# Loading the last sixteen w_out weight units in two halves, with matching finer waits on the scalar and tensor engines

A Trainium2 kernel in raw Bass, reviewed for correctness before it was run.

## The reference

~~~python
import math
import jax, jax.numpy as jnp
from jax import lax
import numpy as np
D_MODEL = 2048
BATCH = 1
SEQ = 512
DEPTH = 1
HEAD_DIM = D_MODEL // 16
A_HEADS = 6
A_KV_HEADS = 2
A_GROUP = A_HEADS // A_KV_HEADS
A_WINDOW = 128
B_HEADS = 6
B_PATTERNS = ((128, 1), (512, 4), (2048, 16))
M_HEADS = 4
MEM_LEN = 256
BLOCK = 128
REL_BUCKETS = 32
REL_MAX_EXACT = 16
REL_MAX_DISTANCE = 2048
D_FF = 5632
CONV_WIDTH = 3
EPS = 1e-6
NEG = -1e30
A_Q = A_HEADS * HEAD_DIM
A_KV = A_KV_HEADS * HEAD_DIM
B_W = B_HEADS * HEAD_DIM
M_W = M_HEADS * HEAD_DIM
MIX_WIDTH = A_Q + B_W + M_W
IN_COLS = A_Q + 2 * A_KV + 3 * B_W + M_W
REL_HEADS = A_HEADS + B_HEADS
kernel_name = "hybrid_swa_sink_dilated_mem_convffn"
def rms_norm(x, g):
    xf = x.astype(jnp.float32)
    y = xf * lax.rsqrt(jnp.mean(xf * xf, axis=-1, keepdims=True) + EPS)
    return (y * g.astype(jnp.float32)).astype(x.dtype)
def rel_bucket(dist):
    n = jnp.maximum(dist, 0)
    nf = jnp.maximum(n, 1).astype(jnp.float32)
    large = REL_MAX_EXACT + (jnp.log(nf / REL_MAX_EXACT)
                             / math.log(REL_MAX_DISTANCE / REL_MAX_EXACT)
                             * (REL_BUCKETS - REL_MAX_EXACT)).astype(jnp.int32)
    large = jnp.minimum(large, REL_BUCKETS - 1)
    return jnp.where(n < REL_MAX_EXACT, n, large)
def rel_bias_block(table, dilation, n_kv, n_group):
    rel = jnp.arange(BLOCK)[:, None] + BLOCK - jnp.arange(2 * BLOCK)[None, :]
    b = table[rel_bucket(rel * dilation)]
    return jnp.moveaxis(b, -1, 0).reshape(n_kv, n_group, BLOCK, 2 * BLOCK).astype(jnp.float32)
def banded_attention(q, k, v, bias, max_dist, sink=None):
    N, L, KV, G, Dh = q.shape
    nb = L // BLOCK
    qb = q.reshape(N, nb, BLOCK, KV, G, Dh)
    def two_blocks(t):
        tb = t.reshape(N, nb, BLOCK, KV, Dh)
        prev = jnp.pad(tb, ((0, 0), (1, 0), (0, 0), (0, 0), (0, 0)))[:, :-1]
        return jnp.concatenate([prev, tb], axis=2)
    kb, vb = two_blocks(k), two_blocks(v)
    s = jnp.einsum('nbqhgd,nbkhd->nbhgqk', qb, kb,
                   preferred_element_type=jnp.float32) * (Dh ** -0.5)
    rel = jnp.arange(BLOCK)[:, None] + BLOCK - jnp.arange(2 * BLOCK)[None, :]
    key_pos = jnp.arange(nb)[:, None] * BLOCK + jnp.arange(2 * BLOCK)[None, :] - BLOCK
    valid = ((rel >= 0) & (rel <= max_dist))[None] & (key_pos >= 0)[:, None, :]
    s = jnp.where(valid[None, :, None, None], s + bias[None, None], NEG)
    m = jnp.max(s, axis=-1)
    if sink is not None:
        sk = sink.astype(jnp.float32).reshape(KV, G)[None, None, :, :, None]
        m = jnp.maximum(m, sk)
    p = jnp.exp(s - m[..., None])
    den = jnp.sum(p, axis=-1)
    if sink is not None:
        den = den + jnp.exp(sk - m)
    o = jnp.einsum('nbhgqk,nbkhd->nbqhgd', p.astype(v.dtype), vb,
                   preferred_element_type=jnp.float32)
    o = o / jnp.transpose(den, (0, 1, 4, 2, 3))[..., None]
    lse = jnp.transpose(m + jnp.log(den), (0, 1, 4, 2, 3))
    return o.reshape(N, L, KV, G, Dh), lse.reshape(N, L, KV, G)
def mixer_a(q, k, v, sinks, bias_a):
    Bn, S = q.shape[:2]
    qg = q.reshape(Bn, S, A_KV_HEADS, A_GROUP, HEAD_DIM)
    o, _ = banded_attention(qg, k, v, bias_a, A_WINDOW - 1, sinks)
    return o.reshape(Bn, S, A_Q).astype(q.dtype)
def mixer_b(q, k, v, table_b):
    Bn, S = q.shape[:2]
    outs, lses = [], []
    for window, dil in B_PATTERNS:
        span = window // dil
        unit = dil * BLOCK
        S_pad = -(-S // unit) * unit
        M = S_pad // dil
        def by_class(t):
            t = jnp.pad(t, ((0, 0), (0, S_pad - S), (0, 0), (0, 0)))
            t = t.reshape(Bn, M, dil, B_HEADS, HEAD_DIM).transpose(0, 2, 1, 3, 4)
            return t.reshape(Bn * dil, M, B_HEADS, HEAD_DIM)
        qc, kc, vc = by_class(q), by_class(k), by_class(v)
        bias = rel_bias_block(table_b, dil, B_HEADS, 1)
        o, lse = banded_attention(qc[:, :, :, None], kc, vc, bias, span)
        o = o.reshape(Bn, dil, M, B_HEADS, HEAD_DIM).transpose(0, 2, 1, 3, 4)
        o = o.reshape(Bn, S_pad, B_HEADS, HEAD_DIM)[:, :S]
        lse = lse.reshape(Bn, dil, M, B_HEADS).transpose(0, 2, 1, 3).reshape(Bn, S_pad, B_HEADS)[:, :S]
        outs.append(o)
        lses.append(lse)
    w = jax.nn.softmax(jnp.stack(lses, axis=0), axis=0)
    o = jnp.sum(w[..., None] * jnp.stack(outs, axis=0), axis=0)
    return o.reshape(Bn, S, B_W).astype(q.dtype)
def mixer_mem(q, mk, mv):
    Bn, S = q.shape[:2]
    s = jnp.einsum('bshd,bmhd->bhsm', q, mk,
                   preferred_element_type=jnp.float32) * (HEAD_DIM ** -0.5)
    p = jax.nn.softmax(s, axis=-1)
    o = jnp.einsum('bhsm,bmhd->bshd', p.astype(mv.dtype), mv)
    return o.reshape(Bn, S, M_W)
def conv_glu_ffn(h, w_up, conv_w, conv_b, w_down):
    u = h @ w_up
    c = lax.conv_general_dilated(u, conv_w[:, None, :].astype(u.dtype), window_strides=(1,),
                                 padding=[(CONV_WIDTH - 1, 0)],
                                 dimension_numbers=('NWC', 'WIO', 'NWC'),
                                 feature_group_count=2 * D_FF) + conv_b
    gate, val = jnp.split(c, 2, axis=-1)
    return (jax.nn.gelu(gate, approximate=True) * val) @ w_down
def setup_inputs(seed: int = 0) -> dict:
    key = jax.random.key(seed)
    ks = jax.random.split(key, 20)
    f32 = jnp.float32
    def nrm(k, shape, scale):
        return jax.random.normal(k, shape, f32) * scale
    def gain(k, shape):
        return 1.0 + 0.05 * jax.random.normal(k, shape, f32)
    return {
        "x": nrm(ks[0], (BATCH, SEQ, D_MODEL), 1.0),
        "mem": nrm(ks[1], (BATCH, MEM_LEN, D_MODEL), 1.0),
        "rel_bias": nrm(ks[2], (REL_BUCKETS, REL_HEADS), 0.2),
        "g_mix_pre": gain(ks[3], (DEPTH, D_MODEL)),
        "w_in": nrm(ks[4], (DEPTH, D_MODEL, IN_COLS), D_MODEL ** -0.5),
        "a_sinks": nrm(ks[5], (DEPTH, A_HEADS), 0.5),
        "g_mem": gain(ks[6], (DEPTH, D_MODEL)),
        "w_mem_kv": nrm(ks[7], (DEPTH, D_MODEL, 2 * M_W), D_MODEL ** -0.5),
        "g_out": gain(ks[8], (DEPTH, MIX_WIDTH)),
        "w_out": nrm(ks[9], (DEPTH, MIX_WIDTH, D_MODEL), MIX_WIDTH ** -0.5),
        "g_mix_post": gain(ks[10], (DEPTH, D_MODEL)),
        "g_ffn_pre": gain(ks[11], (DEPTH, D_MODEL)),
        "w_up": nrm(ks[12], (DEPTH, D_MODEL, 2 * D_FF), D_MODEL ** -0.5),
        "conv_w": nrm(ks[13], (DEPTH, CONV_WIDTH, 2 * D_FF), CONV_WIDTH ** -0.5),
        "conv_b": nrm(ks[14], (DEPTH, 2 * D_FF), 0.01),
        "w_down": nrm(ks[15], (DEPTH, D_FF, D_MODEL), D_FF ** -0.5),
        "g_ffn_post": gain(ks[16], (DEPTH, D_MODEL)),
    }
def reference(x, mem, rel_bias, g_mix_pre, w_in, a_sinks, g_mem, w_mem_kv, g_out, w_out,
              g_mix_post, g_ffn_pre, w_up, conv_w, conv_b, w_down, g_ffn_post):
    Bn, S, _ = x.shape
    splits = [A_Q, A_Q + A_KV, A_Q + 2 * A_KV, A_Q + 2 * A_KV + B_W,
              A_Q + 2 * A_KV + 2 * B_W, A_Q + 2 * A_KV + 3 * B_W]
    bias_a = rel_bias_block(rel_bias[:, :A_HEADS], 1, A_KV_HEADS, A_GROUP)
    table_b = rel_bias[:, A_HEADS:]
    for l in range(DEPTH):
        h = rms_norm(x, g_mix_pre[l])
        proj = h @ w_in[l]
        qa, ka, va, qb, kb, vb, qm = jnp.split(proj, splits, axis=-1)
        qa = qa.reshape(Bn, S, A_HEADS, HEAD_DIM)
        ka = ka.reshape(Bn, S, A_KV_HEADS, HEAD_DIM)
        va = va.reshape(Bn, S, A_KV_HEADS, HEAD_DIM)
        qb = qb.reshape(Bn, S, B_HEADS, HEAD_DIM)
        kb = kb.reshape(Bn, S, B_HEADS, HEAD_DIM)
        vb = vb.reshape(Bn, S, B_HEADS, HEAD_DIM)
        qm = qm.reshape(Bn, S, M_HEADS, HEAD_DIM)
        mkv = rms_norm(mem, g_mem[l]) @ w_mem_kv[l]
        mk, mv = jnp.split(mkv, 2, axis=-1)
        mk = mk.reshape(Bn, MEM_LEN, M_HEADS, HEAD_DIM)
        mv = mv.reshape(Bn, MEM_LEN, M_HEADS, HEAD_DIM)
        oa = mixer_a(qa, ka, va, a_sinks[l], bias_a)
        ob = mixer_b(qb, kb, vb, table_b)
        om = mixer_mem(qm, mk, mv)
        y = jnp.concatenate([
            rms_norm(oa, g_out[l, :A_Q]),
            rms_norm(ob, g_out[l, A_Q:A_Q + B_W]),
            rms_norm(om, g_out[l, A_Q + B_W:]),
        ], axis=-1) @ w_out[l]
        x = x + rms_norm(y, g_mix_post[l])
        h = rms_norm(x, g_ffn_pre[l])
        f = conv_glu_ffn(h, w_up[l], conv_w[l], conv_b[l], w_down[l])
        x = x + rms_norm(f, g_ffn_post[l])
    return x
_drawn_inputs = setup_inputs
def setup_inputs(seed=0):
    import zlib
    import numpy as np
    out = dict(_drawn_inputs(seed))
    spreads = {}
    factors = {'a_sinks': 8.0, 'conv_b': 6.922}
    for name, (base, spread) in spreads.items():
        noise = np.random.default_rng([zlib.crc32(name.encode()), seed]).standard_normal(out[name].shape)
        drawn = base * np.exp(spread * noise) if base else spread * noise
        out[name] = __import__('jax').numpy.asarray(drawn.astype(out[name].dtype))
    for name, factor in factors.items():
        out[name] = (out[name] * factor).astype(out[name].dtype)
    return out
~~~

## The kernel before

This version passed the check below.

Parts that the change does not touch are left out, as marked.

~~~python
import math
from contextlib import ExitStack
import numpy as np
import concourse.bass as bass
from concourse import mybir
F32 = mybir.dt.float32
F32R = mybir.dt.float32r
BF16 = mybir.dt.bfloat16
ACT = mybir.ActivationFunctionType
ALU = mybir.AluOpType
AX = mybir.AxisListType
P = 128
D = 2048
S = 512
MEM = 256
HD = 128
TT = S // P
KT = D // P
MT = MEM // P
A_HEADS, A_KV, B_HEADS, M_HEADS = 6, 2, 6, 4
HEADS = A_HEADS + B_HEADS + M_HEADS
A_Q = A_HEADS * HD
B_W = B_HEADS * HD
M_W = M_HEADS * HD
COL_QA = 0
COL_KA = A_Q
COL_VA = COL_KA + A_KV * HD
COL_QB = COL_VA + A_KV * HD
COL_KB = COL_QB + B_W
COL_VB = COL_KB + B_W
COL_QM = COL_VB + B_W
FF = 5632
FT = FF // P
REL_BUCKETS, REL_EXACT, REL_MAX = 32, 16, 2048
A_WINDOW = 128
B_PATTERNS = ((128, 1), (512, 4), (2048, 16))
EPS = 1e-6
NEG = -1e30
SCALE = HD ** -0.5
BLK = 512
UNIT = 2048
QTR = UNIT // 4
RLEN = 640
U_MEM = 0
U_V = U_MEM + 8
U_STRIPS = U_MEM + 4
U_KA = U_V + 8
U_QA = U_KA + 2
U_B = U_QA + 6
U_M = U_B + 12
U_OUT = U_M + 4
U_SPLIT = U_OUT + 8
U_FFN = U_SPLIT + 16
QK = KT // 2
HALF_S = S // 2
CHUNKS = FT // 2
N_PROD = 7
HPS = 2 * N_PROD
PAIRED = range(3, CHUNKS - 1)
H_DOWN = CHUNKS * HPS
N_PAIRS = FT // 2
N_PASS = 4
N_STEP = N_PASS * N_PAIRS
N_DOWN = 2 * N_STEP
LAST = N_STEP - 4
HALF_ORDER = ([(d, half) for d in range(LAST) for half in range(2)]
              + [(d, half) for half in range(2) for d in range(LAST, N_STEP)])
N_RING = N_DOWN - 4
# ... lines 69 to 71 left out
LEFT_OF = {P1: OP_A11, P2: OP_A12, P6: OP_S2, P5: OP_S1, P7: OP_S3, P3: OP_S4, P4: OP_A22}
LEFT_COUNT = (2, 4, 6, 7, 8, 9, 10)
EARLY = [(c, p, f) for c in range(2) for p in (P1, P2) for f in range(2)]
SEQ = EARLY + [(c, p, f) for c in range(CHUNKS) for p in range(N_PROD) for f in range(2)
               if (c, p, f) not in EARLY]
def place(c, p, f=0):
    return SEQ.index((c, p, f)) if c < 2 else HPS * c + 2 * p + f
SNAP_OF = (P1, P6, P5, P3)
SNAPS = [(0, 0, 0), (0, 0, 1), (0, 1, 0), (0, 1, 1), (0, 2, 0), (0, 2, 1), (1, 0, 0), (1, 0, 1),
# ... lines 81 to 87 left out
SA_OPS, SB_OPS = 4, 3
SA_SLOTS, SB_SLOTS = 14, 18
# ... lines 90 to 115 left out
ITEMS = left_items()
ITEM_OF = {}
for _i, (_w, _kind, _p, _slot, _free, _stage) in enumerate(ITEMS):
    ITEM_OF.setdefault((_kind, _p), []).append(_i)
ITEMS_AT = {}
# ... lines 121 to 130 left out
SUMS = ([(n, what, m) for n in range(2) for what, m in
# ... lines 132 to 135 left out
KEEPS = [(n, what, m) for n in range(2) for what in ("12", "21", "11") for m in range(2)]
# ... lines 137 to 140 left out
TAIL_T = (0, 1, 2, 3)
TASKS = ([("A", h, b) for h in range(A_HEADS) for b in range(TT)]
         + [("B", h, b) for h in range(B_HEADS) for b in range(TT)]
         + [("M", h, b) for h in range(M_HEADS) for b in range(TT)])
N_TASKS = len(TASKS)
N_A, N_B = A_HEADS * TT, B_HEADS * TT
# ... lines 147 to 164 left out
N_STEPS = N_TASKS + 2
STEP_AT, LONE = step_of_slot()
SLOT_NORM_M = 4 * U_OUT + N_STEPS - LONE - 1
ACC_MEM, ACC_V, ACC_PAIR = 0, 4, 12
N_ACC1 = ACC_PAIR + 24
TURN_H = ((0, 1, 2, 3, 4, 5, 6, 7), (0, 1, 4, 5, 2, 3, 6, 7))
TURN_MEM, TURN_MK, TURN_X, TURN_O = 0, 16, 18, 34
# ... lines 172 to 177 left out
NB_MEM, NB_X, NB_A, NB_B, NB_M, NB_Y = 0, 1, 2, 3, 4, 5
NB_F = NB_Y + 2 * TT
N_BATCH = NB_F + TT
SQ_MEM, SQ_X, SQ_A, SQ_B, SQ_M = 2, 5, 9, 13, 17
SQUARE_AT = {(0, 3): ("mem", 0), (1, 2): ("mem", 1), (2, 2): ("x", 0), (2, 3): ("x", 1), (3, 3): ("x", 2)}
X_SCALE_AT = {(5, 1): (0, 1), (6, 0): (2, 3)}
SLOT_TURN_X = 4 * U_V - 5
MEM_PIECES = (slice(0, BLK), slice(BLK, 2 * BLK), slice(2 * BLK, D))
# ... lines 186 to 192 left out
NORM_AT = norm_slots()
NORM = {"A": (NB_A, SQ_X, 0, A_HEADS, N_A), "B": (NB_B, SQ_A, A_HEADS, B_HEADS, N_A + N_B),
        "M": (NB_M, SQ_B, A_HEADS + B_HEADS, M_HEADS, N_TASKS)}
SQUARES = ([("y", c, t) for c in range(2) for t in range(TT)]
           + [("y", 2, 0), ("y", 2, 1), ("y", 3, 0), ("y", 3, 1), ("x", 0, 0), ("x", 0, 1), ("x", 1, 0),
              ("x", 1, 1), ("y", 2, 2), ("y", 2, 3), ("y", 3, 2), ("y", 3, 3), ("x", 2, 0), ("x", 2, 1),
              ("x", 3, 0), ("x", 3, 1)])
YX_NORMS = (("y", 0), ("y", 1), ("x", 0), ("x", 1), ("y", 2), ("y", 3), ("x", 2), ("x", 3))
def out_unit(u):
    v = u - U_SPLIT
    if v < 0:
        return (u - U_OUT) // 4, (u - U_OUT) % 4, range(TT)
    return 2 + v % 8 // 4, v % 4, range(v // 8 * 2, v // 8 * 2 + 2)
def y_index(c, t):
    return 4 * c + t if c < 2 else 8 + 4 * (t // 2) + 2 * (c - 2) + t % 2
def y_ring(c, t):
    return t if c < 2 else 2 * (c - 2) + t % 2
def yx_square(what, a, b):
    return SQ_M + SQUARES.index((what, a, b))
def yx_batch(what, t):
    return NB_Y + YX_NORMS.index((what, t))
def ssq_col(n):
    if n >= SQ_M:
        what, a, b = SQUARES[n - SQ_M]
        n = SQ_M + (4 * a + b if what == "y" else 4 * TT + 2 * a + b)
    return n if n < SQ_X else n + 1
def raw_count(u):
    return 16 * (u // 2 + 1 + sum(1 for w in range(U_V, U_V + 4) if w <= u and w % 2 == u % 2))
def completions():
    out, count = [], 0
    def before_last():
        nonlocal count
        count += 1
        out.append(("acc", count))
    for c in range(2):
        before_last()
        out.append(("unit", U_MEM + 4 * c + 4))
    for first, chunks in ((U_V, 2), (U_KA, 0), (U_OUT, 2)):
        for c in range(chunks):
            for _ in range(3):
                before_last()
            out.append(("unit", first + 4 * c + 4))
        for u in range(U_KA, U_OUT, 2) if first == U_KA else ():
            before_last()
            out.append(("unit", u + 2))
    for i in range(4):
        before_last()
        out.append(("unit", U_SPLIT + 4 * i + 4))
    return out, count
COMPLETE, N_BEFORE = completions()
def acc_evacuated(u, r):
    q = 4 * u + r - 1
    if q < 0 or q == 4 * U_OUT - 1:
        return None
    u, r = q // 4, q % 4
    if u < U_V:
        if (u - U_MEM) % 4 == 3 and r % 2 == 1:
            return ACC_MEM + 2 * ((u - U_MEM) // 4) + r // 2
    elif u < U_KA:
        if (u - U_V) % 4 == 3:
            return ACC_V + 4 * ((u - U_V) // 4) + r
    elif u < U_OUT:
        if (u - U_KA) % 2 == 1 and r % 2 == 1:
            return ACC_PAIR + 2 * ((u - U_KA) // 2) + r // 2
    return None
def bias_tables():
    dist = (S - 1) - np.arange(RLEN)
    onehot = np.zeros((REL_BUCKETS + 2, RLEN), np.float32)
    for y, d in enumerate(dist):
# ... lines 262 to 268 left out
        onehot[REL_BUCKETS, y] = 0.0 if 0 <= d < A_WINDOW else NEG
        c = sum(1 for w, s in B_PATTERNS if d >= 0 and d % s == 0 and d // s <= w // s)
        onehot[REL_BUCKETS + 1, y] = math.log(c) if c else NEG
    users = np.zeros((2, A_HEADS + B_HEADS), np.float32)
# ... lines 273 to 275 left out
def build(nc, x, mem, rel_bias, g_mix_pre, w_in, a_sinks, g_mem, w_mem_kv, g_out, w_out,
# ... lines 277 to 281 left out
    w_mem_d = w_mem_kv.rearrange("l d n -> (l d) n")
    w_out_d = w_out.rearrange("l d n -> (l d) n")
    w_up_d = w_up.rearrange("l d n -> (l d) n")
    w_down_d = w_down.rearrange("l d n -> (l d) n")
# ... lines 286 to 288 left out
    with ExitStack() as ctx:
        def sb(name, shape, dt=F32):
            return ctx.enter_context(nc.sbuf_tensor(name, shape, dt))
        def overlay(*parts):
            with ExitStack() as place:
                return [place.enter_context(nc.sbuf_tensor(n, s, d)) for n, s, d in parts]
        def sem(name):
            return ctx.enter_context(nc.semaphore(name))
# ... lines 297 to 311 left out
        rstd = sb("rstd", [P, N_BATCH, TT])
        raw = sb("raw", [P, 2, UNIT])
        w_hi = sb("w_hi", [P, 2, UNIT], F32R)
        w_lo = sb("w_lo", [P, 2, UNIT], F32R)
# ... lines 316 to 321 left out
        (a22_both, u_gate, u_val, c_gate, c_val) = overlay(
            *left("a22"), ("u_gate", [P, 2, S], F32), ("u_val", [P, 2, S], F32),
            ("c_gate", [P, 2, S], F32), ("c_val", [P, 2, S], F32))
        (d_tok, f1) = overlay(("d_tok", [P, 4096], F32R), ("f1", [P, TT, 2, BLK], F32))
        tokens = sb("tokens", [P, TT * D])
        (mem_tok, hot, rel, stage, gain_stage, rsum) = overlay(
# ... lines 328 to 345 left out
        (_, g_row) = overlay(gap("skip_q", 24), ("g_row", [P, D], F32))
        (f0, _, d_snap) = overlay(("f0", [P, TT, 2, BLK], F32), gap("skip_raw", 16), ("d_snap", [P, 1536], F32R))
        strip_b = sb("strip_b", [P, B_HEADS, S])
        strip_a = sb("strip_a", [P, A_HEADS, 2 * P])
# ... lines 350 to 362 left out
        kept_u2 = (snaps[:, 2, :, :].rearrange("p h n -> p (h n)"), junk32[:, :])
        raw_q = [raw[:, i, :].rearrange("p (k n) -> p k n", n=2 * P) for i in range(2)]
        hp_raw = raw[:, :, :].rearrange("p s (h n) -> p (s h) n", h=2)
        ring = [ctx.enter_context(nc.psum_tensor(f"ring{i}", [P, BLK], F32)) for i in range(4)]
        side = [ctx.enter_context(nc.psum_tensor(f"side{i}", [P, BLK], F32)) for i in range(4)]
        score_ps, turn_ps, value_ps = side[0:2], side[2], side[3]
        reversed_bias = nc.dram_tensor("reversed_bias", [A_HEADS + B_HEADS, RLEN], F32)
        copies = nc.dram_tensor("copies", [A_HEADS + B_HEADS, P, RLEN], F32)
        x1_d = nc.dram_tensor("x1_d", [TT, P, D], F32)
        sa_d = nc.dram_tensor("sa_d", [N_PAIRS, P, SA_OPS, HALF_S], F32)
        t3_d = nc.dram_tensor("t3_d", [2, N_PAIRS, P, BLK], F32)
        sb_d = nc.dram_tensor("sb_d", [N_PAIRS, P, SB_OPS, HALF_S], F32)
        raw_in = [sem(f"raw_in{i}") for i in range(2)]
        mem_in, x_in = [sem(f"mem_in{i}") for i in range(3)], [sem(f"x_in{t}") for t in range(TT)]
        gain_mem_in = sem("gain_mem_in")
# ... lines 378 to 500 left out
        def seg(d, i, n=1):
            return raw_slots[d % 4][:, i * BLK:(i + n) * BLK]
        def blocks_in(d):
            return down_in[d % 4], sum(32 if k < 2 * N_PAIRS else 48 for k in range(d % 4, d + 1, 4))
        def block_sum_count(d, name):
            if d < 2 * N_PAIRS:
# ... lines 507 to 510 left out
        def half_width(e):
            return BLK if HALF_ORDER[e][1] and e >= 4 * N_PAIRS else 2 * BLK
        def half_source(e):
            d, half = HALF_ORDER[e]
            return seg(d, 2 * half, half_width(e) // BLK)
        def half_at(e):
            if e >= N_RING:
                first = 2 * BLK * (e - N_RING)
                return [late[:, at:at + BLK] for at in (first, first + BLK)]
            return [w[:, e % 4, 0:half_width(e)] for w in (hp_hi, hp_lo)]
        region = {"hi": act_hi[:, :, :].rearrange("p k n -> p (k n)"),
# ... lines 522 to 531 left out
        def left_op(kind, p, op, m):
            slot = p % SA_SLOTS if kind == "A" else p % SB_SLOTS
            cols = slice(op * HALF_S + m * P, op * HALF_S + (m + 1) * P)
            return [x[:, cols] for x in left_at(kind, slot)]
        def stage_at(i):
            kind, where = ITEMS[i][1], ITEMS[i][5]
# ... lines 538 to 545 left out
        def stage_sem(i):
            where = ITEMS[i][5]
            return stage_in[where], 16 * sum(1 for item in ITEMS[:i + 1] if item[5] == where)
        bank_x, bank_y, bank_v, bank_w = side[0:2], ring[2:4], ring[0:2], side[2:4]
        def f_at(n, m, what):
            row, col = int(what[0]) - 1, int(what[1]) - 1
            return (f0, f1)[n][:, m + 2 * row, col, :]
        def f_row(n, t):
            return (f0, f1)[n][:, t, :, :]
# ... lines 555 to 561 left out
        def _(sp):
            def rows(w, first, count, cols):
                return w[first:first + count * P, cols].rearrange("(k p) n -> p k n", p=P)
            def strips(u):
                h = u - U_STRIPS
                if h == 0:
                    sp.wait_ge(bias_copied, 2)
                    sp.dma_start(reversed_bias[:, :], rsum[:, :]).then_inc(bias_out, 16)
                if h == 1:
                    sp.wait_ge(bias_out, 16)
                if 1 <= h < A_HEADS + B_HEADS:
                    for head in (0, 1) if h == 1 else (h,):
                        sp.dma_start(copies[head], bass.AP(tensor=reversed_bias, offset=head * RLEN,
                                                           ap=[[0, P], [1, RLEN]])).then_inc(copied, 16)
                h = u - U_STRIPS - (A_HEADS + B_HEADS)
                if 0 <= h < A_HEADS + B_HEADS:
                    if h == 0:
                        sp.wait_ge(copied, 16 * (A_HEADS + B_HEADS))
                    dst, near = (strip_a[:, h, :], 2 * P) if h < A_HEADS else (strip_b[:, h - A_HEADS, :], S)
                    src = bass.AP(tensor=copies, offset=h * P * RLEN + S - near + P - 1,
                                  ap=[[RLEN - 1, P], [1, near]])
                    sp.dma_start(dst, src).then_inc(strip_a_in if h < A_HEADS else strip_b_in, 16)
            def load(u, src, n, part=slice(None)):
                if u >= 2:
                    sp.wait_ge(lo_done, 4 * (u - 1))
                sp.dma_start(raw[:, u % 2, :].rearrange("p (k n) -> p k n", n=n)[:, :, part],
                             src).then_inc(raw_in[u % 2], 16)
                if part.start != 0:
                    strips(u)
            sp.dma_start(gain_stage[:, 0, :], gain_row(g_mem)).then_inc(gain_mem_in, 16)
            def load_mem(i):
                sp.dma_start(mem_tok[:, :, MEM_PIECES[i]], mem_d[:, :, MEM_PIECES[i]]).then_inc(mem_in[i], 16)
            def load_x(t):
                sp.dma_start(x_tok[:, t, :], x_d[:, t, :]).then_inc(x_in[t], 16)
            def small_loads():
                for i, g in ((1, g_mix_pre), (2, g_out), (3, g_ffn_pre)):
                    sp.dma_start(gain_stage[:, i, :], gain_row(g)).then_inc(gain_in, 16)
                sp.dma_start(hot[:, :], onehot[:, :]).then_inc(bias_in, 16)
                sp.dma_start(rel[0:REL_BUCKETS, :], rel_bias[:, :]).then_inc(bias_in, 16)
                sp.dma_start(rel[REL_BUCKETS:, :], users[:, :]).then_inc(bias_in, 16)
                for i in range(3):
                    sp.dma_start(stage[0:2 * FT, i, :], conv_w_d[i]).then_inc(conv_in, 16)
                sp.dma_start(stage[0:2 * FT, 3, :], conv_b_d).then_inc(conv_in, 16)
                sp.dma_start(sinks[:, :], a_sinks.to_broadcast([P, A_HEADS])).then_inc(sinks_in, 16)
            load_mem(0)
            for u in range(U_V):
                c, kk = u // 4, u % 4
                load(u, rows(w_mem_d, kk * 4 * P, 4, slice(c * BLK, (c + 1) * BLK)), BLK)
                if u < 2:
                    load_mem(u + 1)
                if u == 1:
                    small_loads()
                if 2 <= u < 2 + TT:
                    load_x(u - 2)
            for u in range(U_V, U_KA):
                c, kk = (u - U_V) // 4, (u - U_V) % 4
                half = A_KV * HD
                if c == 0:
                    load(u, rows(w_in_d, kk * 4 * P, 4, slice(COL_VA, COL_VA + half)), BLK, slice(0, half))
                    load(u, rows(w_in_d, kk * 4 * P, 4, slice(COL_VB, COL_VB + half)), BLK, slice(half, BLK))
                else:
                    load(u, rows(w_in_d, kk * 4 * P, 4, slice(COL_VB + half, COL_VB + half + BLK)), BLK)
            def pair(u, col):
                for kh in range(2):
                    load(u + kh, rows(w_in_d, kh * 8 * P, 8, slice(col, col + 2 * P)), 2 * P)
            pair(U_KA, COL_KA)
            for i in range(3):
                pair(U_QA + 2 * i, COL_QA + 2 * i * P)
            for i in range(3):
                pair(U_B + 4 * i, COL_KB + 2 * i * P)
                pair(U_B + 4 * i + 2, COL_QB + 2 * i * P)
            for i in range(2):
                pair(U_M + 2 * i, COL_QM + 2 * i * P)
            def load_b(name, c, at):
                col = 2 * P * c + (FF if name[1] == "2" else 0)
                sp.dma_start(at[:, :, :], b_quarters[int(name[0]) - 1][:, :, col:col + 2 * P]
                             ).then_inc(b_in[name][c % 2], 16)
            def spill_x1(t):
                sp.wait_ge(x1_ready, 2 * t + 2)
                sp.dma_start(x1_d[t], resid[:, t, :]).then_inc(x1_out[t], 16)
            for u in range(U_OUT, U_FFN):
                c, kk, _ = out_unit(u)
                if u == U_OUT + 5:
                    sp.wait_ge(o_stored, N_TASKS)
                    load_b("11", 0, b11_at(0))
                if u == U_OUT + 7:
                    load_b("12", 0, b12_at)
                if u == U_FFN - 2:
                    spill_x1(0)
                    spill_x1(1)
                load(u, rows(w_out_d, kk * 4 * P, 4, slice(c * BLK, (c + 1) * BLK)), BLK)
            def load_early(i, name, at):
                col, row = (FF if name[1] == "2" else 0), int(name[0]) - 1
                sp.dma_start(early[at][:, :, :], b_quarters[row][:, :, (1 - i // 2) * 2 * P + col:
                             (1 - i // 2) * 2 * P + col + 2 * P]).then_inc(early_in[i], 16)
            sp.wait_ge(x1_out[0], 16)
            sp.wait_ge(h_scaled, 1)
            load_early(2, "22", 0)
            sp.wait_ge(x1_out[1], 16)
            sp.wait_ge(h_scaled, 2)
            load_early(1, "21", 1)
            sp.wait_ge(lo_done, 4 * (U_FFN - 1))
            load_b("22", 0, b22_at)
            sp.wait_ge(lo_done, 4 * U_FFN)
            load_b("21", 0, b21_at(0))
            sp.wait_ge(t_done, 2)
            load_early(0, "11", 0)
            spill_x1(2)
            spill_x1(3)
            sp.wait_ge(acc_free, 16)
            load_b("11", 1, b11_at(1))
            def spill(c):
                for f in range(2):
                    sp.wait_ge(prod_done, 2 * c + f + 1)
                    if f == 0:
# ... lines 677 to 686 left out
            def load_down(d):
                v, p = pass_pair(d)
                k1, k2 = slice(2 * p * P, (2 * p + 1) * P), slice((2 * p + 1) * P, (2 * p + 2) * P)
                n1, n2 = [slice(h * D // 2 + v % 2 * BLK, h * D // 2 + v % 2 * BLK + BLK) for h in range(2)]
                s = d % 4
                if v < 2:
# ... lines 693 to 707 left out
            def load_item(i):
                _, kind, p, _, _, where = ITEMS[i]
                last = stage_before(i)
                if last is not None:
                    sp.wait_ge(a_lo_done, last + 1)
                elif where < 4:
# ... lines 714 to 792 left out
            for n, t in ((1, 0), (1, 1), (0, 0), (1, 2), (0, 1), (0, 2), (1, 3), (0, 3)):
                if n or t > 1:
                    sp.wait_ge(out_ready, t + 1 if t < 2 else 2 * t - n)
                else:
# ... lines 797 to 801 left out
        def _(pool):
# ... lines 803 to 806 left out
            for c in range(PAIRED[0], CHUNKS):
                pool.wait_ge(hp_lo_done, place(c, P1, 1) + 1)
                pool.wait_ge(*b_landed("12", c))
                pool.dma_start(b11_at(c)[:, :, :].rearrange("p k n -> p (k n)"),
                               b12_at[:, :, :].rearrange("p k n -> p (k n)"), accum_op=ALU.add).then_inc(t1_in, 16)
                pool.wait_ge(*b_landed("22", c))
                pool.wait_ge(t1_in, 16 * (c - PAIRED[0] + 1))
                pool.dma_start(b12_at[:, :, :].rearrange("p k n -> p (k n)"),
                               raw[:, 0, :], accum_op=ALU.add).then_inc(t3_in, 16)
                pool.wait_ge(hp_lo_done, place(c, P6, 1) + 1)
                pool.wait_ge(*b_landed("21", c))
                pool.dma_start(raw[:, 1, :], b21_at(c)[:, :, :].rearrange("p k n -> p (k n)"),
                               accum_op=ALU.add).then_inc(t4_in, 16)
        @block.scalar
        def _(act):
            def square(src, width, n):
                if n > 0:
                    act.wait_ge(squared, n)
                act.activation(junk[:, 0:width], src, ACT.Square,
                               accum_out=ssq[:, ssq_col(n):ssq_col(n) + 1]).then_inc(squared, 1)
            def take_root(b, n=TT):
                act.wait_ge(ms_ready, b + 1)
                act.activation(root[:, b, 0:n], mean_sq[:, b, 0:n], ACT.Sqrt).then_inc(root_ready, 1)
            def split_hi(u, r):
                s = u % 2
                if r == 0:
                    act.wait_ge(raw_in[s], raw_count(u))
                    if u >= 2:
                        act.wait_ge(unit_used, u - 1)
                act.activation(w_hi[:, s, r * QTR:(r + 1) * QTR], raw[:, s, r * QTR:(r + 1) * QTR],
                               ACT.Copy).then_inc(hi_done, 1)
            def turn_to_hi(n, dst, gain):
                act.wait_ge(turned, n + 1)
                act.activation(dst, turn_bank(n)[:, 0:dst.shape[-1]], ACT.Copy,
                               scale=gain).then_inc(turn_hi, 1)
            def copy_acc(n):
                wait_complete(act, n)
                src, scale = ring[n % 4], 1.0
                if n < ACC_V:
                    c, t = n // 2, n % 2
                    dst, scale = (mk_tok, mv)[c][:, t, :], rstd[:, NB_MEM, t:t + 1]
                    act.wait_ge(rstd_ready, NB_MEM + 1)
                elif n < ACC_PAIR:
                    c, t = (n - ACC_V) // 4, n % 4
                    if n == ACC_V:
                        act.wait_ge(turned, TURN_X + KT)
                    dst = v_tok[:, t, c * BLK:(c + 1) * BLK]
                else:
                    i, j = (n - ACC_PAIR) // 2, n % 2
                    dst, scale = pair_place(i, j)
                    if scores_before(i):
# ... lines 858 to 892 left out
            def y_square(c, t):
                wait_complete(act, N_ACC1 + y_index(c, t))
                square(ring[y_ring(c, t)][:, :], BLK, yx_square("y", c, t))
            def x1_square(t, half):
                act.wait_ge(x1_ready, 2 * t + half + 1)
                square(resid[:, t, half * D // 2:(half + 1) * D // 2], D // 2, yx_square("x", t, half))
            def scale_h(t, cols):
                b = yx_batch("x", t)
                act.wait_ge(rstd_ready, b + 1)
                act.activation(x_tok[:, t, cols], resid[:, t, cols], ACT.Copy,
                               scale=rstd[:, b, 0:1]).then_inc(h_scaled_act, 1)
            def h_from_psum(half, pair):
# ... lines 905 to 913 left out
            def h_to_hi(op, batch):
# ... lines 915 to 917 left out
                else:
                    act.wait_ge(h_ready_dve, 4 * batch + 4)
                act.wait_ge(unit_used, U_SPLIT + 13)
                left_to_hi(lefts[op][0][:, 4 * batch:4 * batch + 4, :].rearrange("p k (t n) -> p k t n", t=2),
                           h_t(0, k0, 4))
# ... lines 923 to 954 left out
            for u in range(U_FFN - 1):
                for r in range(4):
# ... lines 957 to 980 left out
                    n = acc_evacuated(u, r)
                    if n is not None:
                        copy_acc(n)
                    k = 4 * u + r - SLOT_TURN_X
# ... lines 985 to 990 left out
                    k = turned_in(u, r)
                    if k is not None:
                        turn_to_hi(TURN_O + k, act_hi[:, k, :], gains[:, 2, k:k + 1])
                    if U_OUT <= u < U_SPLIT and (u - U_OUT) % 4 == 3:
                        y_square((u - U_OUT) // 4, r)
                    if u >= U_SPLIT:
                        split_step(u - U_SPLIT, r)
                if u == U_OUT - 1:
                    copy_acc(N_ACC1 - 1)
# ... lines 1000 to 1245 left out
        def _(dve):
# ... lines 1247 to 1252 left out
            def split_lo(u, r):
# ... lines 1254 to 1256 left out
                dve.tensor_tensor(w_lo[:, s, q], raw[:, s, q], w_hi[:, s, q].bitcast(F32),
                                  ALU.subtract).then_inc(lo_done, 1)
            def total(dst, a, b):
                dve.tensor_tensor(dst, a, b, ALU.add).then_inc(t_done, 1)
# ... lines 1261 to 1359 left out
            def x1_stats(t):
# ... lines 1361 to 1366 left out
                dve.scalar_tensor_tensor(out=mean_sq[:, yx_batch("x", t), 0:1], in0=ssq[:, c + 1:c + 2],
                                         scalar=1.0 / D, in1=mean0[:, t:t + 1], op0=ALU.mult,
                                         op1=ALU.add).then_inc(ms_ready, 1)
            def scale_h(t, cols=slice(0, D)):
                dve.wait_ge(x1_ready, 2 * t + 2)
                dve.tensor_scalar(x_tok[:, t, cols], resid[:, t, cols], rstd[:, yx_batch("x", t), 0:1], None,
# ... lines 1373 to 1383 left out
            def h_to_lo(op, batch):
                k0 = QK * (op == OP_A12) + 4 * batch
                hi, lo = [w[:, 4 * batch:4 * batch + 4, :].rearrange("p k (t n) -> p k t n", t=2) for w in lefts[op]]
                dve.wait_ge(unit_used, U_SPLIT + 14)
                left_to_lo(LEFT_COUNT[op] - 1 + batch, lo, h_t(0, k0, 4), hi)
            def split_step(v, r):
# ... lines 1390 to 1805 left out
        def _(pe):
# ... lines 1807 to 1810 left out
            def tokens_quarter(u, r, k0, n, first, last, before=None, ks=range(4)):
                s = u % 2
                for k in ks:
                    if before is not None:
                        before(k0 + k)
                    mm = three(ring[n % 4][:, :], act_hi[:, k0 + k, r * P:(r + 1) * P],
                               act_lo[:, k0 + k, r * P:(r + 1) * P],
                               w_hi[:, s, k * BLK:(k + 1) * BLK], w_lo[:, s, k * BLK:(k + 1) * BLK],
                               first and k == 0, last and k == 3)
                return mm
            def pair_quarter(s, kh, r, bank, before=None):
                j = r // 2
                for k in range(4 * (r % 2), 4 * (r % 2) + 4):
                    if before is not None:
                        before(k)
                    c = slice(k * 2 * P + j * P, k * 2 * P + (j + 1) * P)
                    mm = three(bank[:, :], w_hi[:, s, c], w_lo[:, s, c], act_hi[:, 8 * kh + k, :],
                               act_lo[:, 8 * kh + k, :], kh == 0 and k == 0, kh == 1 and k == 7)
# ... lines 1829 to 1933 left out
                    for k in (2 * pair, 2 * pair + 1):
                        for t in range(2):
                            mm = pe.transpose(side[m % 4][:, (2 * (k % 2) + t) * P:(2 * (k % 2) + t + 1) * P],
                                              x_tok[:, 2 * half + t, k * P:(k + 1) * P], ident[:, :])
                    mm.then_inc(h_turned, 1)
            pe.wait_ge(mem_in[0], 16)
            for k in range(4):
                if k == 3:
                    pe.wait_ge(gains_ready, 1)
                turn_mem(k)
            for u in range(U_FFN):
                if u < U_MEM + 4:
                    pe.wait_ge(turn_free, TURN_MEM + 4 * (u + 1))
                if U_OUT <= u < U_OUT + 4:
                    if u == U_OUT + 3:
                        pe.wait_ge(o_scaled, 3 * TT)
                        for k in range(12, KT):
                            turn_o(k)
                if u == U_MEM + 5:
                    pe.wait_ge(conv_ready, 2)
                    pe.wait_ge(acc_copied, 2)
                    for i in range(2):
                        turn(TURN_MK + i, [mk_tok[:, t, h * HD:(h + 1) * HD]
                                           for h in (2 * i, 2 * i + 1) for t in range(MT)])
                if u > 0:
                    pe.wait_ge(lo_done, 4 * (u + 1))
                for r in range(4):
                    if u == 0 and r < 2:
                        pe.wait_ge(lo_done, 2 * (r + 1))
                    if u < U_MEM + 3 and r < 2:
                        if u < 2 and r == 0:
                            pe.wait_ge(mem_in[u + 1], 16)
                        for k in range(4 * (u + 1) + 2 * r, 4 * (u + 1) + 2 * r + 2):
                            turn_mem(k)
                    if (u, r) == (U_MEM + 1, 2):
                        bias_by_distance()
                    if (u, r) == (U_MEM + 2, 2):
                        conv_columns()
                    k = 4 * u + r - SLOT_TURN_X
                    if 0 <= k < KT:
                        if k == 0:
                            pe.wait_ge(x_scaled, TT // 2)
                            pe.wait_ge(x_scaled_act, TT // 2)
                        turn(TURN_X + k, [x_tok[:, t, k * P:(k + 1) * P] for t in range(TT)])
                    if 4 * u + r in STEP_AT:
                        step(STEP_AT[4 * u + r])
                    k = turned_in(u, r)
                    if k is not None:
                        if k == 0:
                            pe.wait_ge(o_scaled, TT)
                        if k == 2:
                            pe.wait_ge(acc_copied, N_ACC1 - 1)
                        if (u, r) == (U_OUT, 0):
# ... lines 1987 to 1989 left out
                    if u < U_V:
                        c, kk, t = u // 4, u % 4, r // 2
                        n = ACC_MEM + 2 * c + t
                        for k in (2 * (r % 2), 2 * (r % 2) + 1):
                            K = 4 * kk + k
                            mm = three(ring[n % 4][:, :], m_hi[:, K, t * P:(t + 1) * P],
                                       m_lo[:, K, t * P:(t + 1) * P],
                                       w_hi[:, u % 2, k * BLK:(k + 1) * BLK],
                                       w_lo[:, u % 2, k * BLK:(k + 1) * BLK], K == 0, K == KT - 1)
                        done = kk == 3 and r % 2 == 1
                    elif u < U_KA:
                        if u < U_V + 4 and r == 0:
                            pe.wait_ge(turn_free, TURN_X + 4 * (u - U_V + 1))
                        c, kk = (u - U_V) // 4, (u - U_V) % 4
                        n = ACC_V + 4 * c + r
                        if kk == 0:
                            pe.wait_ge(acc_copied, n - 3)
                        mm = tokens_quarter(u, r, 4 * kk, n, kk == 0, kk == 3)
                        done = kk == 3
                    elif u < U_OUT:
                        i, kh = (u - U_KA) // 2, (u - U_KA) % 2
# ... lines 2011 to 2015 left out
                    else:
                        c, kk, ts = out_unit(u)
                        if u < U_SPLIT:
                            t, ks = r, range(4)
                        else:
                            t, ks = ts[r // 2], range(r % 2 * 2, r % 2 * 2 + 2)
                        if kk == 0 and c > 0 and ks[0] == 0:
                            pe.wait_ge(acc_free, bank_freed(c, t))
                        if u == U_SPLIT + 12 and r == 0:
                            pe.wait_ge(h_scaled, 2)
                            turn_h(0, range(4))
                        if u == U_SPLIT + 13 and r == 2:
                            turn_h(0, range(4, 8))
                        mm = tokens_quarter(u, t, 4 * kk, y_ring(c, t), kk == 0, kk == 3,
                                            turned_o if c == 0 and r == 0 else None, ks)
                        done = kk == 3 and ks[-1] == 3
                    if r == 3:
                        mm.then_inc(unit_used, 1)
# ... lines 2034 to 2046 left out
            def product(c, p, f):
# ... lines 2048 to 2076 left out
                for k in range(QK):
                    if c == 0 and f == 0 and p <= P6 and k % 4 == 0:
                        pe.wait_ge(left_lo, LEFT_COUNT[LEFT_OF[p]] - 1 + k // 4)
                    w = slice(k * P, (k + 1) * P)
                    first, last = k == 0 and p not in (P6, P5, P3, P4), k == QK - 1
                    if c in PAIRED:
                        mm = two(bank, both[LEFT_OF[p]][:, :, k, :], hp_hi[:, h % 4, w], hp_lo[:, h % 4, w], first, last)
# ... lines 2084 to 2116 left out
            def down_product(d, name, m):
# ... lines 2118 to 2124 left out
                hi, lo = left_op("AB"[v // 2], p, op, m)
                w_hi_, w_lo_ = [x[:, at * BLK:(at + 1) * BLK] for x in half_at(HALF_ORDER.index((d, half)))]
                return three(bank_of(v, name, m)[:, :], hi, lo, w_hi_, w_lo_, j == 0, j == N_PAIRS - 1)
            for d in range(N_STEP - 4):
# ... lines 2129 to 2154 left out
def kernel(**inputs):
# ... lines 2156 to 2162 left out
    for name, a in [(n, inputs[n]) for n in names] + [("onehot", onehot), ("users", users)]:
        a = np.ascontiguousarray(a)
        arrays[f"in_{name}"] = a
        args.append(nc.dram_tensor(f"in_{name}", a.shape, mybir.dt.from_np(a.dtype), kind="ExternalInput").ap())
    args.append(nc.dram_tensor("out", (1, S, D), F32, kind="ExternalOutput").ap())
# ... lines 2168 to 2171 left out
~~~

## The change

For the units from U_SPLIT on, each 2048-column w_out unit now arrives as two DMAs of two k-blocks each. The first half can be loaded as soon as the first two quarters of the buffer's previous unit have been split. ACT starts splitting after the first half lands, and PE starts its matmuls after two split quarters instead of four. This shortens the wait per unit while keeping the two-deep raw buffer and the existing semaphores.

~~~diff
--- before.py
+++ after.py
@@ -215,10 +215,14 @@
     if n >= SQ_M:
         what, a, b = SQUARES[n - SQ_M]
         n = SQ_M + (4 * a + b if what == "y" else 4 * TT + 2 * a + b)
     return n if n < SQ_X else n + 1
+def in_halves(u):
+    return u >= U_SPLIT
+def pieces(u):
+    return 2 if in_halves(u) or U_V <= u < U_V + 4 else 1
 def raw_count(u):
-    return 16 * (u // 2 + 1 + sum(1 for w in range(U_V, U_V + 4) if w <= u and w % 2 == u % 2))
+    return 16 * sum(pieces(w) for w in range(u % 2, u + 1, 2))
 def completions():
     out, count = [], 0
     def before_last():
         nonlocal count
@@ -587,8 +591,16 @@
                 sp.dma_start(raw[:, u % 2, :].rearrange("p (k n) -> p k n", n=n)[:, :, part],
                              src).then_inc(raw_in[u % 2], 16)
                 if part.start != 0:
                     strips(u)
+            def load_parts(u, w, row, cols):
+                n = 4 // pieces(u)
+                for k in range(0, 4, n):
+                    if u >= 2:
+                        sp.wait_ge(lo_done, 4 * (u - 2) + k + n)
+                    sp.dma_start(raw[:, u % 2, k * BLK:(k + n) * BLK].rearrange("p (k n) -> p k n", n=BLK),
+                                 rows(w, row + k * P, n, cols)).then_inc(raw_in[u % 2], 16)
+                strips(u)
             sp.dma_start(gain_stage[:, 0, :], gain_row(g_mem)).then_inc(gain_mem_in, 16)
             def load_mem(i):
                 sp.dma_start(mem_tok[:, :, MEM_PIECES[i]], mem_d[:, :, MEM_PIECES[i]]).then_inc(mem_in[i], 16)
             def load_x(t):
@@ -648,9 +660,12 @@
                     load_b("12", 0, b12_at)
                 if u == U_FFN - 2:
                     spill_x1(0)
                     spill_x1(1)
-                load(u, rows(w_out_d, kk * 4 * P, 4, slice(c * BLK, (c + 1) * BLK)), BLK)
+                if in_halves(u):
+                    load_parts(u, w_out_d, kk * 4 * P, slice(c * BLK, (c + 1) * BLK))
+                else:
+                    load(u, rows(w_out_d, kk * 4 * P, 4, slice(c * BLK, (c + 1) * BLK)), BLK)
             def load_early(i, name, at):
                 col, row = (FF if name[1] == "2" else 0), int(name[0]) - 1
                 sp.dma_start(early[at][:, :, :], b_quarters[row][:, :, (1 - i // 2) * 2 * P + col:
                              (1 - i // 2) * 2 * P + col + 2 * P]).then_inc(early_in[i], 16)
@@ -828,10 +843,14 @@
                 act.wait_ge(ms_ready, b + 1)
                 act.activation(root[:, b, 0:n], mean_sq[:, b, 0:n], ACT.Sqrt).then_inc(root_ready, 1)
             def split_hi(u, r):
                 s = u % 2
+                if in_halves(u):
+                    if r % 2 == 0:
+                        act.wait_ge(raw_in[s], raw_count(u) - 16 * (r == 0))
+                elif r == 0:
+                    act.wait_ge(raw_in[s], raw_count(u))
                 if r == 0:
-                    act.wait_ge(raw_in[s], raw_count(u))
                     if u >= 2:
                         act.wait_ge(unit_used, u - 1)
                 act.activation(w_hi[:, s, r * QTR:(r + 1) * QTR], raw[:, s, r * QTR:(r + 1) * QTR],
                                ACT.Copy).then_inc(hi_done, 1)
@@ -1954,13 +1973,13 @@
                     pe.wait_ge(acc_copied, 2)
                     for i in range(2):
                         turn(TURN_MK + i, [mk_tok[:, t, h * HD:(h + 1) * HD]
                                            for h in (2 * i, 2 * i + 1) for t in range(MT)])
-                if u > 0:
+                if u > 0 and not in_halves(u):
                     pe.wait_ge(lo_done, 4 * (u + 1))
                 for r in range(4):
-                    if u == 0 and r < 2:
-                        pe.wait_ge(lo_done, 2 * (r + 1))
+                    if (u == 0 or in_halves(u)) and r < 2:
+                        pe.wait_ge(lo_done, 4 * u + 2 * (r + 1))
                     if u < U_MEM + 3 and r < 2:
                         if u < 2 and r == 0:
                             pe.wait_ge(mem_in[u + 1], 16)
                         for k in range(4 * (u + 1) + 2 * r, 4 * (u + 1) + 2 * r + 2):
~~~

## The check

The check is the build for the chip, then a run in the instruction-level simulator with its race detector on. The run must end, and the outputs must be finite and agree with the reference within bounds. The ways it can end:

A. it passes
B. a data race: two accesses to the same memory (SBUF, PSUM or DRAM) that nothing orders, a PSUM bank conflict among them
C. a semaphore race: a wait that different increments can meet, or an increment or clear that is not ordered with a wait and can change what the wait sees
D. deadlock or hang: instructions wait on each other for ever, whether the build finds the cycle, the simulator stops, or the run times out
E. NaN or inf turns up in an output or on the way
F. wrong values: finite, but they differ from the reference by more than the check allows
G. a read of memory that was never written or still holds another tile's data, or an access out of bounds
H. the build refuses the kernel: no space, an operand or instruction that the hardware rules do not allow, or a check of the builder such as low-precision accumulation
I. the chip stops the program with an error

## The review, before the run

**Unit numbers.** U_V=8, U_KA=16, U_OUT=40, U_SPLIT=48, U_FFN=64. `in_halves` covers u=48..63.

**raw WAR: safe.** QTR and BLK are both 512, so DMA half k covers quarters k and k+1. It waits for `lo_done >= 4*(u-2)+k+n`, that is, quarters 0–1 or 2–3 of unit u-2. The DVE subtraction reads both `raw` and `w_hi`, so its increment also covers ACT's read.

**PE waits: safe.** In split units `ks = range(r % 2 * 2, r % 2 * 2 + 2)`. So r=0 needs quarters 0–1 (`lo_done >= 4u+2`) and r=1 needs all four (4u+4). Quarters r=2 and r=3 are already covered. Only `split_lo` is shown incrementing `lo_done`.

**w_hi and w_lo reuse: unchanged.** `act.wait_ge(unit_used, u - 1)` still stands at r==0.

**Shapes, `strips`, deadlock: safe.**
- `rows(w, row + k * P, 2, cols)` matches a `[P, 2, 512]` destination.
- `strips(u)` does nothing for u>=48.
- The second half waits for 4(u-1), the same as the old load, and the first half waits for less. No new cycle appears on the SP queue.

**Totals of raw_in: correct.** On the even slot:
- raw_count(46) = 16·(24+2) = 416
- raw_count(48) = 448
- raw_count(50) = 480

The new `raw_count` equals the old one below U_SPLIT.

**Intermediate waits on raw_in: not safe.** Both halves of a unit increment the same semaphore, `raw_in[u % 2]`. ACT now waits for the middle value: `act.wait_ge(raw_in[s], raw_count(u) - 16 * (r == 0))`.

For u=48, call the halves A48 and B48.
- A48 is issued at `lo_done >= 186` and B48 at `lo_done >= 188`.
- Both thresholds come from splitting unit 46. Neither says that A48 has landed, so both DMAs can be in flight together.
- ACT's wait for 432 is meant to be met by A48's sixteen increments. B48's sixteen, or a mixture such as ten from A48 and six from B48, also take 416 to 432.
- ACT would then read `raw[:, 0, 0:512]` while A48 is still writing it.

Issue order on SP does not help. The Trainium skill's DMA page says completion is not FIFO per issuing engine. It also says two in-flight DMAs sharing one semaphore can let a wait pass early, and it asks for one semaphore per in-flight slot.

**The same fault crosses units.** A50 is issued at `lo_done >= 194`, after only quarters 0–1 of unit 48 have been split. At that point the r==2 wait for 448 may still be pending on B48. A48 plus A50 also gives 448, so the full-count wait of every split unit that has a successor on its slot is ambiguous too.

The old code avoided this. `load` waited for `lo_done >= 4*(u-1)`, so the previous load on that slot had been consumed before the next was issued. The two-part V loads shared a semaphore, but ACT waited only for their sum.

The visible rest of the kernel follows the same discipline. `mem_in`, `x_in`, `x1_out` and `early_in` have one semaphore per piece, and `blocks_in` waits for whole steps.

**Values.** If completions happened to come in issue order, the data would be right. No arithmetic, PSUM bank or accumulation flag changes. A run without the detector could look clean, but the check runs with it on.

**Least trust:** the `raw_in` wait in `split_hi` at r==0, together with the shared increment in `load_parts`. One semaphore per half and slot would close both ambiguities.

Chances: A 13%, B 6%, C 77%, D 1%, E 0.5%, F 1%, G 1%, H 0.5%, I 0%.

Forecast: C.

## The result

The version failed with a semaphore race.

~~~text
SemaphoreRace: Activation (I-2448) waits for semaphore $100 raw_in0 >= 432, which can be met by SP (I-205) (incremented it to 432) and also by SP (I-207) (incremented it to 448): on hardware the wait may pass after either.
~~~

## The repair

A later version passed the same check. Against the failing version:

~~~diff
--- before.py
+++ after.py
@@ -212,22 +212,22 @@
 def yx_batch(what, t):
     return NB_Y + YX_NORMS.index((what, t))
 def ssq_col(n):
     if n >= SQ_M:
         what, a, b = SQUARES[n - SQ_M]
         n = SQ_M + (4 * a + b if what == "y" else 4 * TT + 2 * a + b)
     return n if n < SQ_X else n + 1
 def in_halves(u):
     return u >= U_SPLIT
-def pieces(u):
-    return 2 if in_halves(u) or U_V <= u < U_V + 4 else 1
 def raw_count(u):
-    return 16 * sum(pieces(w) for w in range(u % 2, u + 1, 2))
+    return 16 * sum((2 if U_V <= w < U_V + 4 else 1) for w in range(u % 2, u + 1, 2))
+def half_count(u):
+    return 16 * sum(in_halves(w) for w in range(u % 2, u + 1, 2))
 def completions():
     out, count = [], 0
     def before_last():
         nonlocal count
         count += 1
         out.append(("acc", count))
     for c in range(2):
         before_last()
         out.append(("unit", U_MEM + 4 * c + 4))
@@ -371,18 +371,19 @@
         side = [ctx.enter_context(nc.psum_tensor(f"side{i}", [P, BLK], F32)) for i in range(4)]
         score_ps, turn_ps, value_ps = side[0:2], side[2], side[3]
         reversed_bias = nc.dram_tensor("reversed_bias", [A_HEADS + B_HEADS, RLEN], F32)
         copies = nc.dram_tensor("copies", [A_HEADS + B_HEADS, P, RLEN], F32)
         x1_d = nc.dram_tensor("x1_d", [TT, P, D], F32)
         sa_d = nc.dram_tensor("sa_d", [N_PAIRS, P, SA_OPS, HALF_S], F32)
         t3_d = nc.dram_tensor("t3_d", [2, N_PAIRS, P, BLK], F32)
         sb_d = nc.dram_tensor("sb_d", [N_PAIRS, P, SB_OPS, HALF_S], F32)
         raw_in = [sem(f"raw_in{i}") for i in range(2)]
+        half_in = [sem(f"half_in{i}") for i in range(2)]
         mem_in, x_in = [sem(f"mem_in{i}") for i in range(3)], [sem(f"x_in{t}") for t in range(TT)]
         gain_mem_in = sem("gain_mem_in")
         gain_in, bias_in, conv_in, sinks_in = sem("gain_in"), sem("bias_in"), sem("conv_in"), sem("sinks_in")
         bias_out, copied = sem("bias_out"), sem("copied")
         strip_a_in, strip_b_in = sem("strip_a_in"), sem("strip_b_in")
         x_again, g_in, out_done = sem("x_again"), sem("g_in"), sem("out_done")
         b_in = {n: [sem(f"b{n}_in{i}") for i in range(2)] for n in ("11", "21", "12", "22")}
         early_in = [sem(f"early_in{i}") for i in range(3)]
         x1_out = [sem(f"x1_out{t}") for t in range(TT)]
@@ -587,24 +588,25 @@
                     sp.dma_start(dst, src).then_inc(strip_a_in if h < A_HEADS else strip_b_in, 16)
             def load(u, src, n, part=slice(None)):
                 if u >= 2:
                     sp.wait_ge(lo_done, 4 * (u - 1))
                 sp.dma_start(raw[:, u % 2, :].rearrange("p (k n) -> p k n", n=n)[:, :, part],
                              src).then_inc(raw_in[u % 2], 16)
                 if part.start != 0:
                     strips(u)
             def load_parts(u, w, row, cols):
-                n = 4 // pieces(u)
+                n = 2
                 for k in range(0, 4, n):
                     if u >= 2:
                         sp.wait_ge(lo_done, 4 * (u - 2) + k + n)
+                    landed = (half_in if k else raw_in)[u % 2]
                     sp.dma_start(raw[:, u % 2, k * BLK:(k + n) * BLK].rearrange("p (k n) -> p k n", n=BLK),
-                                 rows(w, row + k * P, n, cols)).then_inc(raw_in[u % 2], 16)
+                                 rows(w, row + k * P, n, cols)).then_inc(landed, 16)
                 strips(u)
             sp.dma_start(gain_stage[:, 0, :], gain_row(g_mem)).then_inc(gain_mem_in, 16)
             def load_mem(i):
                 sp.dma_start(mem_tok[:, :, MEM_PIECES[i]], mem_d[:, :, MEM_PIECES[i]]).then_inc(mem_in[i], 16)
             def load_x(t):
                 sp.dma_start(x_tok[:, t, :], x_d[:, t, :]).then_inc(x_in[t], 16)
             def small_loads():
                 for i, g in ((1, g_mix_pre), (2, g_out), (3, g_ffn_pre)):
                     sp.dma_start(gain_stage[:, i, :], gain_row(g)).then_inc(gain_in, 16)
@@ -838,23 +840,22 @@
                 if n > 0:
                     act.wait_ge(squared, n)
                 act.activation(junk[:, 0:width], src, ACT.Square,
                                accum_out=ssq[:, ssq_col(n):ssq_col(n) + 1]).then_inc(squared, 1)
             def take_root(b, n=TT):
                 act.wait_ge(ms_ready, b + 1)
                 act.activation(root[:, b, 0:n], mean_sq[:, b, 0:n], ACT.Sqrt).then_inc(root_ready, 1)
             def split_hi(u, r):
                 s = u % 2
-                if in_halves(u):
-                    if r % 2 == 0:
-                        act.wait_ge(raw_in[s], raw_count(u) - 16 * (r == 0))
-                elif r == 0:
+                if r == 0:
                     act.wait_ge(raw_in[s], raw_count(u))
+                elif r == 2 and in_halves(u):
+                    act.wait_ge(half_in[s], half_count(u))
                 if r == 0:
                     if u >= 2:
                         act.wait_ge(unit_used, u - 1)
                 act.activation(w_hi[:, s, r * QTR:(r + 1) * QTR], raw[:, s, r * QTR:(r + 1) * QTR],
                                ACT.Copy).then_inc(hi_done, 1)
             def turn_to_hi(n, dst, gain):
                 act.wait_ge(turned, n + 1)
                 act.activation(dst, turn_bank(n)[:, 0:dst.shape[-1]], ACT.Copy,
                                scale=gain).then_inc(turn_hi, 1)
~~~

## Which parts matter

Each of these was run through the same check:

- only the part of the repair at lines 380 to 380 (from `mem_in, x_in = [sem(f"mem_in{i}") for i in range(3)], [sem(f"x_in{t}")`) of the failing version: failed with a semaphore race, as before
- only the part of the repair at lines 596 to 596 (from `n = 4 // pieces(u)`) of the failing version: failed with a semaphore race, as before
- the repair without its part at lines 600 to 601 (from `sp.dma_start(raw[:, u % 2, k * BLK:(k + n) * BLK].rearrange("p (k n) -`) of the failing version: failed with a semaphore race, as before
- the repair without its part at lines 847 to 852 (from `if in_halves(u):`) of the failing version: failed with a data race ("RaceCondition: Single-core race (core 0) / READ(raw) without proper synchronization with prior op WRITE(raw) that updates raw_in0 to 432, but this READ only waited on raw_in0 >= 416. The prior op is SDMA packets on HWDGE queue of SP (qSPDynamicHW) engines 0,1,2,3,4,5,6,7,8,9,10,11,12,13,14,15 (#98 on engine 0). / Prior Instruction I-205 :  SP DMACopy wait:S[lo_done]>=186 out=[dt.float32@raw_set:[[4096, 128], [512, 2], [1, 512]]] in=[dt.float32@in_w_out_set+1024:[[2048, 128], [262144, 2], [1, 512]]] queue=qSPDynamicHW mode=Copy oob_is_err=True cce_op=AluO")

## Why

**The lines.** `load_parts` splits each unit from U_SPLIT on into two DMAs, and both end in `.then_inc(raw_in[u % 2], 16)`. ACT then waits for the value between them: `act.wait_ge(raw_in[s], raw_count(u) - 16 * (r == 0))`.

**The arithmetic.** On the even slot, units 0 to 46 are 24 units. Units 8 and 10 come in two parts, which adds two loads, so `raw_in[0]` stands at 16·(24+2) = 416 after unit 46.

- Unit 48's first half takes it to 432 and its second half to 448.
- At r == 0, `raw_count(48) - 16` is 432, the number in the message.
- The later data-race report shows I-205 with `wait:S[lo_done]>=186`. That is 4·46+2, the gate of unit 48's first half. I-207, which ends at 448, is then that unit's second half.

**Why nothing orders them.** SP issues the first half at `lo_done >= 186` and the second at `lo_done >= 188`. Both thresholds count split quarters of unit 46. Neither follows from the first half of unit 48 having landed. Both DMAs may be in flight when ACT waits, and sixteen increments from either one, or a mixture, lift 416 to 432. The count cannot say which half is in `raw`, yet ACT reads the first half's quarter next.

**A second ambiguity, by reading only.** Unit 50's first half is issued at `lo_done >= 194`, once quarters 0 and 1 of unit 48 are split. ACT's r == 2 wait for 448 may then still be open, and that DMA could fill it in place of unit 48's second half. The tool's message names only the first wait, so no run shows this one.

**What the repair does.** Second halves get their own semaphores through `landed = (half_in if k else raw_in)[u % 2]`. ACT waits for `raw_in` at r == 0 and for `half_in` at r == 2. `raw_count` and `half_count` count one DMA per split unit on each semaphore.

Each wait now has one possible source:
- Unit 50's first half is issued only after quarters 0 and 1 of unit 48 are split, and so after ACT passed unit 48's `raw_in` wait.
- Unit 50's second half is issued at `lo_done >= 196`, and so after ACT passed unit 48's `half_in` wait.

This is a cure: a count reached now means that the particular bytes have landed.

**What the partial runs decide.**
- The semaphore declaration alone failed as before, since nothing used it.
- `n = 2` alone failed as before. For these units `4 // pieces(u)` is already 2, so by itself that line changes nothing; the repair needs it because it removes `pieces`.
- The repair without the changed increment failed as before. The second half still raised `raw_in` past a wait of 432.
- The repair without the new `split_hi` waits became a data race. With the new `raw_count(48)` of 432, the old expression waits for 416, which unit 46 alone reaches. That is the `raw_in0 >= 416` in the message.

So the separate increment and the matching wait are both needed. The new `raw_count` and `half_count` were not dropped singly in any run. By reading, the failing version's `raw_count` with the new increments and waits would ask for 448 at r == 0, more than `raw_in` would then hold.

The earlier `lo_done` gates on the loads and the finer PE waits are untouched in the version that passed, so they did not have to be taken back. The earlier gates do let a load be issued sooner, which is what opens the second ambiguity above.

## On a chip

Yes, it could do harm: the Trainium skill's page "DMA: Bandwidth & Descriptors" says each of up to 16 DMA engines posts its own increment, and that two DMAs in flight on one semaphore can let a wait pass before the first has landed, with stale partitions seen on trn2 in such a case. Here ACT could round old words of `raw` into `w_hi` without any error being raised. No chip run of this kernel is shown.

## The review in hindsight

The review was right in both letter and place. The deciding step was to ask what the two issue gates prove: "Both thresholds come from splitting unit 46. Neither says that A48 has landed". It had already computed 416 and 448, so the middle value 432 and its two possible sources followed directly, and the tool reported exactly that pair.

Checking the totals and the waits separately also helped. "Totals of raw_in: correct" would have closed the matter if only final counts had been compared.

The proposed cure, one semaphore per half and slot, is what the repair does. The cross-unit ambiguity it adds for the r == 2 wait holds by reading, but no run isolates it. No real flaw in the argument is visible.

## What to carry to other kernels

When one load is cut into several DMAs, look for any wait on an intermediate count of a semaphore they share. Ask whether a later increment can be issued before that wait has passed and while the earlier piece may still be in flight; if it can, the count does not say which piece has landed, even when every total is right. Give each piece that is waited for by itself its own semaphore, and change the increment and the wait together: here the repair lacking either one still failed. Also check the next trip's first piece against this trip's last wait, since relaxing a buffer-reuse gate may let it be issued earlier.
